# A change to a kernel

A Trainium2 kernel in raw Bass. Each change is traced through the code before it is run; then its result is given, and at the end why.

## The inputs

From the reference program:

~~~python
D_MODEL = 2048
BATCH = 1
SEQ = 256
DEPTH = 2
N_MIXERS = 2
N_S5 = (DEPTH + 1) // 2
N_DSA = DEPTH // 2
S5_GROUP = 16
S5_GROUPS = D_MODEL // S5_GROUP
S5_STATE = 64
DT_MIN = 0.001
DT_MAX = 0.1
N_HEADS = 16
HEAD_DIM = D_MODEL // N_HEADS
IDX_HEADS = 16
IDX_DIM = 64
TOPK_MAX = 256
Q_BLOCK = 128
ROPE_THETA = 10000.0
DSA_IN = 3 * D_MODEL + IDX_HEADS * IDX_DIM + IDX_HEADS + IDX_DIM
D_FF = ((8 * D_MODEL // 3 + 255) // 256) * 256
ALPHA = (2.0 * DEPTH) ** 0.25
BETA = (8.0 * DEPTH) ** -0.25
LN_EPS = 1e-5
kernel_name = "hybrid_s5_dsa_deepnorm_adaln"
_drawn_inputs = setup_inputs
def setup_inputs(seed: int = 0) -> dict:
    key = jax.random.key(seed)
    ks = jax.random.split(key, 24)
    f32 = jnp.float32
    D = D_MODEL
    def nrm(k, shape, scale):
        return jax.random.normal(k, shape, f32) * scale
    x = nrm(ks[0], (BATCH, SEQ, D), 1.0)
    c = nrm(ks[1], (BATCH, D), 1.0)
    positions = (jax.random.randint(ks[2], (BATCH, 1), 0, 4096) + jnp.arange(SEQ)[None, :]).astype(jnp.int32)
    ada_w = nrm(ks[3], (DEPTH, D, 6 * D), 0.1 * D ** -0.5)
    ada_b = nrm(ks[4], (DEPTH, 6 * D), 0.01)
    ln_g = 1.0 + nrm(ks[5], (DEPTH, 2, D), 0.02)
    ln_b = nrm(ks[6], (DEPTH, 2, D), 0.02)
    s5_in_w = nrm(ks[7], (N_S5, D, D), D ** -0.5)
    n_idx = jnp.arange(S5_STATE, dtype=f32)
    s5_a_re = -0.5 * jnp.exp(nrm(ks[8], (N_S5, S5_GROUPS, S5_STATE), 0.05))
    s5_a_im = math.pi * n_idx + nrm(ks[9], (N_S5, S5_GROUPS, S5_STATE), 0.05)
    s5_log_dt = jax.random.uniform(ks[10], (N_S5, S5_GROUPS), f32, math.log(DT_MIN), math.log(DT_MAX))
    s5_b_re = nrm(ks[11], (N_S5, S5_GROUPS, S5_STATE, S5_GROUP), (2 * S5_GROUP) ** -0.5)
    s5_b_im = nrm(ks[12], (N_S5, S5_GROUPS, S5_STATE, S5_GROUP), (2 * S5_GROUP) ** -0.5)
    s5_c_re = nrm(ks[13], (N_S5, S5_GROUPS, S5_GROUP, S5_STATE), S5_STATE ** -0.5)
    s5_c_im = nrm(ks[14], (N_S5, S5_GROUPS, S5_GROUP, S5_STATE), S5_STATE ** -0.5)
    s5_d = nrm(ks[15], (N_S5, D), 1.0)
    s5_glu_w = nrm(ks[16], (N_S5, D, 2 * D), D ** -0.5)
    s5_glu_w = s5_glu_w.at[:, :, :D].multiply(BETA)
    s5_glu_b = nrm(ks[17], (N_S5, 2 * D), 0.01)
    dsa_in_w = nrm(ks[18], (N_DSA, D, DSA_IN), D ** -0.5)
    dsa_out_w = nrm(ks[19], (N_DSA, D, D), BETA * D ** -0.5)
    ffn_w_in = nrm(ks[20], (DEPTH, D, 2 * D_FF), D ** -0.5)
    ffn_w_out = nrm(ks[21], (DEPTH, D_FF, D), BETA * D_FF ** -0.5)
    return {"x": x, "c": c, "positions": positions, "ada_w": ada_w, "ada_b": ada_b,
            "ln_g": ln_g, "ln_b": ln_b, "s5_in_w": s5_in_w, "s5_a_re": s5_a_re, "s5_a_im": s5_a_im,
            "s5_log_dt": s5_log_dt, "s5_b_re": s5_b_re, "s5_b_im": s5_b_im, "s5_c_re": s5_c_re,
            "s5_c_im": s5_c_im, "s5_d": s5_d, "s5_glu_w": s5_glu_w, "s5_glu_b": s5_glu_b,
            "dsa_in_w": dsa_in_w, "dsa_out_w": dsa_out_w, "ffn_w_in": ffn_w_in, "ffn_w_out": ffn_w_out}
def setup_inputs(seed=0):
    import zlib
    import numpy as np
    out = dict(_drawn_inputs(seed))
    spreads = {}
    factors = {'ada_b': 4.95,
     's5_a_re': 64.0,
     's5_a_im': 36.584,
     's5_log_dt': 37.856,
     's5_b_re': 48.496,
     's5_b_im': 51.208,
     's5_c_re': 49.584,
     's5_c_im': 49.576,
     's5_glu_b': 8.0}
    for name, (base, spread) in spreads.items():
        noise = np.random.default_rng([zlib.crc32(name.encode()), seed]).standard_normal(out[name].shape)
        drawn = base * np.exp(spread * noise) if base else spread * noise
        out[name] = __import__('jax').numpy.asarray(drawn.astype(out[name].dtype))
    for name, factor in factors.items():
        out[name] = (out[name] * factor).astype(out[name].dtype)
    return out
~~~

## The kernel

This version passes the check below. Parts that the changes do not touch are left out, as marked.

~~~python
from contextlib import ExitStack
import numpy as np
import concourse.bass as bass
from concourse import mybir
F32 = mybir.dt.float32
F32R = mybir.dt.float32r
I32 = mybir.dt.int32
ALU = mybir.AluOpType
ACT = mybir.ActivationFunctionType
AXX = mybir.AxisListType.X
ds = bass.ds
P = 128
SEQ = 256
TOK = SEQ // P
D = 2048
KT = D // P
DEPTH = 2
HEADS = 16
HD = D // HEADS
IDX_HEADS = 16
# ... lines 21 to 29 left out
NB = 512
# ... lines 31 to 33 left out
RING = 4
CW = 1024
HALVES = D // CW
AW = 512
AU = D // P
# ... lines 39 to 44 left out
EARLY = 2
# ... lines 46 to 50 left out
HALF = CHUNKS // 2
LEAD = 16
PIECES = ((0, 0), (1, 0), (0, HALF), (1, HALF))
# ... lines 54 to 64 left out
    for at, dim in ((0, HD), (HD // 2, IDX_DIM)):
# ... lines 66 to 72 left out
def build(nc, x, c, positions, ada_w, ada_b, ln_g, ln_b, s5_in_w, s5_a_re, s5_a_im, s5_log_dt, s5_b_re, s5_b_im,
          s5_c_re, s5_c_im, s5_d, s5_glu_w, s5_glu_b, dsa_in_w, dsa_out_w, ffn_w_in, ffn_w_out, consts, out):
    ctx = ExitStack()
    with ctx:
        K = 1024
# ... lines 78 to 82 left out
        for name, size in (("xz", 16 * K), ("aT_hi", 16 * K), ("aT_lo", 16 * K), ("w_raw", 16 * K), ("w_hi", 16 * K),
                           ("w_lo", 16 * K), ("hT_hi", 16 * K), ("hT_lo", 16 * K), ("growA", 8 * K), ("growB", 8 * K),
                           ("ada_raw", 16 * K), ("ada_acc", 4 * K), ("brow", 4 * K), ("lnrow", 8 * K), ("stgA", 4 * K),
                           ("stgB", 4 * K), ("uT", 16 * K), ("ident", 512), ("ones", 512), ("parT", 512),
                           ("sin", 768), ("cos", 768), ("modcol", 768), ("phase", 3 * K), ("small", 768),
                           ("more", 8 * K)):
            region(name, size)
        base = (nc.sbuf_base + 31) // 32 * 32
        ctx.enter_context(nc.sbuf_tensor("slab", [P, top[0] // 4], F32))
        def at(name, where, shape, dtype=F32, plus=0):
            return nc.alloc_sbuf_tensor_at(name, shape, dtype, offset=base + MAP[where] + plus)
        xz = at("xz", "xz", [P, TOK, D])
        hT_hi = at("hT_hi", "hT_hi", [P, KT, SEQ], F32R)
        hT_lo = at("hT_lo", "hT_lo", [P, KT, SEQ], F32R)
        aT_hi = at("aT_hi", "aT_hi", [P, KT, SEQ], F32R)
        aT_lo = at("aT_lo", "aT_lo", [P, KT, SEQ], F32R)
        w_raw = at("w_raw", "w_raw", [P, RING, UK, NB])
        w_hi = at("w_hi", "w_hi", [P, RING, UK, NB], F32R)
        w_lo = at("w_lo", "w_lo", [P, RING, UK, NB], F32R)
        w_hi_more = at("w_hi_more", "uT", [P, RING, UK, NB], F32R)
        w_lo_more = at("w_lo_more", "ada_raw", [P, RING, UK, NB], F32R)
        last_row = at("last_row", "hT_hi", [P, 4, 2, NB])
        grow = at("grow", "growA", [P, 2 * D])
        ada_raw = at("ada_raw", "ada_raw", [P, ARING, AW])
# ... lines 107 to 112 stand in the diff
        early_raw = [at("early_raw0", "growA", [P, 4, AW]), at("early_raw1", "more", [P, 4, AW])]
        early_acc = at("early_acc", "uT", [P, EARLY, AW], plus=12 * K)
        Ddiag = at("Ddiag", "more", [P, KT, P])
        gate_row = at("gate_row", "stgB", [P, NB])
        gate_bias = at("gate_bias", "stgB", [P, NB], plus=2 * K)
        lnrow = at("lnrow", "lnrow", [P, 2, 2, NB])
        glub = at("glub", "lnrow", [P, 2, NB])
        stg = [at("stgA", "stgA", [P, TOK, NB]), at("stgB", "stgB", [P, TOK, NB])]
        ident = at("ident", "ident", [P, P])
        ones = at("ones", "ones", [P, P], F32R)
# ... lines 123 to 125 left out
        modcol = at("modcol", "modcol", [P, 4 * DEPTH * KT])
        csil = at("csil", "small", [P, KT])
        dcol = at("dcol", "small", [P, KT], plus=64)
        scol = at("scol", "small", [P, KT], plus=128)
        bcol = at("bcol", "small", [P, KT], plus=192)
        stats = at("stats", "small", [P, TOK, 4, 6], plus=256)
        mv = at("mv", "small", [P, TOK, 2], plus=448)
        rstd = at("rstd", "small", [P, TOK, 2], plus=480)
        wic = at("wic", "small", [P, TOK, IDX_HEADS], plus=512)
        soft = at("soft", "small", [P, 4, 4], plus=640)
        uT = at("uT", "uT", [P, KT, SEQ])
        st = at("st", "w_hi", [P, CHUNKS, 2, 4, 2, 8])
        Btab = [[at(f"B{d}_{ri}_tab", w, [P, KT, P], plus=ri * 8 * K) for ri in range(2)] for d, w in ((0, "aT_hi"), (1, "aT_lo"))]
        Ctab = [[at(f"C{d}_{ri}_tab", "growB", [P, KT, P], plus=(2 * d + ri) * 8 * K) for ri in range(2)] for d in range(2)]
        K0 = at("K0", "lnrow", [P, KT, P])
        prod = at("prod", "phase", [P, 2, 2, 4, 2, 8])
        tmp = at("tmp", "phase", [P, 2, 4, 2, 8], plus=1024)
        square = at("square", "phase", [P, 3, PAIRS])
        lam1 = at("lam1", "phase", [P, 2, PAIRS], plus=1536)
        lam4 = at("lam4", "phase", [P, 2, 2, 4, 2, 8], plus=2048)
        Bnat = [at("Bnat_re", "w_hi", [P, STATE, GSIZE]), at("Bnat_im", "w_hi", [P, STATE, GSIZE], plus=4 * K)]
        Cnat = [at("Cnat_re", "w_hi", [P, KT, STATE], plus=8 * K), at("Cnat_im", "w_hi", [P, KT, STATE], plus=12 * K)]
        Bbar = [at("Bbar_re", "w_lo", [P, GSIZE, 2, STATE]), at("Bbar_im", "w_lo", [P, GSIZE, 2, STATE], plus=8 * K)]
        Btmp = [at("Btmp0", "aT_hi", [P, STATE, GSIZE]), at("Btmp1", "aT_hi", [P, STATE, GSIZE], plus=4 * K)]
        Bdiag = [at("Bdiag_re", "hT_hi", [P, PAIRS, 2, GSIZE]), at("Bdiag_im", "hT_hi", [P, PAIRS, 2, GSIZE], plus=8 * K)]
        Cmask = [at("Cmask_re", "hT_lo", [P, KT, 2, STATE]), at("Cmask_im", "hT_lo", [P, KT, 2, STATE], plus=8 * K)]
        BLdiag = [at("BLdiag_re", "w_lo", [P, PAIRS, 2, GSIZE]), at("BLdiag_im", "w_lo", [P, PAIRS, 2, GSIZE], plus=8 * K)]
        wide_tmp = [at("wide_tmp0", "w_hi", [P, PAIRS, 2 * GSIZE]), at("wide_tmp1", "w_hi", [P, PAIRS, 2 * GSIZE], plus=8 * K)]
        scratch = [0]
        def pre(name, shape, dtype=F32):
            t = at(name, "uT", shape, dtype, plus=scratch[0])
# ... lines 157 to 167 left out
        staged = [at(f"staged{n}", "uT", [P, 4, SEQ], plus=scratch[0] + n * 4 * K) for n in range(2)]
# ... lines 169 to 187 left out
        assert scratch[0] <= 16 * K
        qkT = at("qkT", "aT_hi", [P, 2 * HEADS, SEQ])
        v = at("v", "uT", [P, TOK, D])
        qiT = at("qiT", "lnrow", [P, IDX_HEADS // 2, SEQ])
        kiT = at("kiT", "phase", [P, SEQ], plus=2048)
        selb = at("selb", "phase", [P, TOK, SEQ])
        rt = at("rt", "phase", [P, NB])
        causal = at("causal", "stgB", [P, TOK, SEQ])
        score = at("score", "stgA", [P, 2, SEQ])
# ... lines 197 to 202 stand in the diff
                at("prob2", "phase", [P, SEQ], plus=2 * K), at("prob3", "sin", [P, SEQ])]
        PS = [ctx.enter_context(nc.psum_tensor("psA", [P, TOK, NB], F32)),
              ctx.enter_context(nc.psum_tensor("psB", [P, TOK, NB], F32))]
        T = ctx.enter_context(nc.psum_tensor("psT", [P, 2, NB], F32))
        M = ctx.enter_context(nc.psum_tensor("psM", [P, 2, NB], F32))
        keys = M[:, 0, SEQ:2 * SEQ].rearrange("p (t c) -> p t c", t=TOK)
        def sem(name):
            return ctx.enter_context(nc.semaphore(name))
        w_landed = [sem(f"w_landed{n}") for n in range(RING)]
        w_hi_ready, w_lo_ready, w_used = sem("w_hi_ready"), sem("w_lo_ready"), sem("w_used")
        ada_landed = [sem(f"ada_landed{n}") for n in range(ARING)]
        acc_split = sem("acc_split")
        ada_used, brow_landed, chunk_summed, chunk_stored = (sem("ada_used"), sem("brow_landed"), sem("chunk_summed"),
                                                          sem("chunk_stored"))
# ... lines 217 to 231 left out
        rec, y_full, gelu_done, g_hi, s5_done = (
            sem("rec"), sem("y_full"), sem("gelu_done"), sem("g_hi"), sem("s5_done"))
# ... lines 234 to 241 left out
        out_ready, out_landed = sem("out_ready"), sem("out_landed")
        class Run:
            def __init__(self, kind, n, w, col, row=0, units=KT // UK, layer=0, part=0, ada=(), dense=None, before=None):
                self.kind, self.n, self.w, self.row, self.units = kind, n, w, row, units
                self.col = col
                self.step = 2 * NB if col[1] - col[0] == NB else NB
                self.layer, self.part, self.before = layer, part, before
                self.ada, self.dense = list(ada), dense
                self.blocks = 1 if kind == "ki" else 2
# ... lines 251 to 262 stand in the diff
                         Run("z", 2, dsa_out_w[0], (0, NB), layer=1, part=2, ada=[(0, 1, 27)], before="attention")]
            done = 0
            for part, n in enumerate(parts):
                ada = [[[(1, 4, 5)], [], []], [[(1, 4, 28)], [], []]][layer][part]
                dense = [[None, (10, 5, 5, 0), (17, 4, 5, 0)], [None, None, None]][layer][part]
                z_ada = [[[(0, 2, 8)], [(0, 2, 15)], []], [[(0, 1, 31)], [], []]][layer][part]
                runs += [Run("ff", n, ffn_w_in[layer], (done * NB, D_FF + done * NB), layer=layer, part=part, ada=ada,
                             dense=dense, before="ln" if part == 0 else None),
                         Run("z", 2, ffn_w_out[layer], (0, NB), row=done * NB, units=2 * n, layer=layer, part=part,
                             ada=z_ada, dense=(21, 1, 13, 0) if (layer, part) == (0, 2) else None)]
                done += n
        attn_out_chunks = 27
        attn_out = next(r for r in runs if r.before == "attention")
        key_run = next(r for r in runs if r.kind == "ki")
        idx_run = next(r for r in runs if r.kind == "idx")
        READ_AT, WEIGH_AT = 5, 7
# ... lines 279 to 281 left out
        for r in runs:
            r.h0 = hs
            r.norm = norms
            if r.before in ("x", "ln"):
                r.hturn = turn
                turn += 4 if r.before == "x" else 4 * TOK
                hs += 4 if r.before == "x" else 4 * TOK
                norms += r.before == "ln"
            r.unit, r.turn, r.use, r.roped, r.aT0 = unit, turn, list(use), roped, aT_parts
            unit += r.per * r.n
            r.turns = {"u": 2, "rope": 2, "idx": 2, "ff": 1, "ki": 1}.get(r.kind, 0)
# ... lines 293 to 295 left out
            roped += r.n * r.blocks if r.kind in ("rope", "idx", "ki") else 0
            aT_parts += r.n if r.kind == "ff" else 0
        runs[-1].final = True
        UNITS, TURNS, NORMS = unit, turn, norms
        AHEAD = RING - 1
        def splits_last(r):
            return r is runs[-1] or runs[runs.index(r) + 1].before == "ln"
        def split(r, i, s):
            return (s == 1 and i == r.n - 1 and splits_last(r)) or (s == 0 and i == 0 and r.before == "ln")
        def next_of(r):
            return None if r is runs[-1] else runs[runs.index(r) + 1]
        slots, tenants, held = [], [], [-1] * (2 * RING)
        for r in runs:
            for i in range(r.n):
                for n in range(r.per):
                    slot = min(range(2 * RING if split(r, i, n // r.units) else RING), key=lambda k: (held[k], -k))
# ... lines 312 to 314 left out
        def high(u):
            return w_hi[:, slots[u]] if slots[u] < RING else w_hi_more[:, slots[u] - RING]
        def low(u):
            return w_lo[:, slots[u]] if slots[u] < RING else w_lo_more[:, slots[u] - RING]
        def key_flat(tile):
            return tile.rearrange("p k n -> p (k n)")[:, 0:KEY_K * KEY_W]
        def key_tile(tile):
            return key_flat(tile).rearrange("p (k n) -> p k n", n=KEY_W)
        def ready_at(sent, place, most, end):
            upto = sent
            while upto < end and upto < sent + most and tenants[upto] < place:
                upto += 1
            return range(sent, upto)
        def filled_to(r):
# ... lines 329 to 336 stand in the diff
            return sum(streamed(k)[3] is None for k in range(q))
        def ada_at(n, per):
            return [k for k in range(AU) if 1 + k * (per - 5) // AU == n]
        def ada_spread(r, i, n):
            c0, count, free, start = r.dense
            total = r.n * r.per - free - start
            return [divmod(e, AU) for e in range(count * AU) if start + e * total // (count * AU) == i * r.per + n]
        def ada_units(r, i, n):
            if r.dense:
                return [(r.dense[0] + c, k) for c, k in ada_spread(r, i, n)]
            q = chunk_of(r, i)
            return [(q, k) for k in ada_at(n, r.per)] if q is not None else []
        def ada_ended(r, i, n, later):
            if r.dense:
                at_ = i * r.per + n - later
                return [r.dense[0] + c for c, k in ada_spread(r, 0, at_) if k == AU - 1] if at_ >= 0 else []
            q = chunk_of(r, i)
            return [q] if q is not None and n == r.per - 5 + later else []
# ... lines 355 to 367 left out
        def col_tile(a):
            n = col_slot(a)[0]
            return col_raw[0][:, n] if n < RING else col_raw[n // 2 - 1][:, n % 2]
# ... lines 371 to 374 left out
        def ada_tile(q, k):
            if q < EARLY:
# ... lines 377 to 380 left out
        def heads_by(step):
            first = min(max(3 * (step - WEIGH_AT), 0), IDX_HEADS)
# ... lines 383 to 398 left out
        def closing(r, i):
            if i:
                return r, i - 1
            before = runs.index(r) - 1
# ... lines 403 to 410 left out
        def product(r, i, s):
            if r is s5_in and i + s == 0:
                return r.unit + crossed.index((r.units - 1, 0)) + 1
            return r.unit + i * r.per + (s + 1) * r.units
# ... lines 415 to 418 left out
        def _(sp):
            sp.dma_start(cst[:], consts).then_inc(in_landed, 16)
            sp.dma_start(cdn[0:KT], c.rearrange("b (t p) -> (b t) p", p=P)).then_inc(in_landed, 16)
            sp.dma_start(cdn[KT:2 * KT], s5_d.rearrange("b (t p) -> (b t) p", p=P)).then_inc(in_landed, 16)
            sp.dma_start(parn[0:64], ln_g.rearrange("i j (t p) -> (i j t) p", p=P)).then_inc(in_landed, 16)
            sp.dma_start(parn[64:128], ln_b.rearrange("i j (t p) -> (i j t) p", p=P)).then_inc(in_landed, 16)
            sp.dma_start(a_re[:], s5_a_re[0]).then_inc(in_landed, 16)
            sp.dma_start(a_im[:], s5_a_im[0]).then_inc(in_landed, 16)
            sp.dma_start(ldt[:], s5_log_dt[0].rearrange("(g o) -> g o", o=1)).then_inc(in_landed, 16)
            for row, c0 in ((0, 0), (32, 3 * D)):
                for layer in range(DEPTH):
                    sp.dma_start(biasn[64 * layer + row:64 * layer + row + 32],
                                 ada_b[layer, c0:c0 + 2 * D].rearrange("(a p) -> a p", p=P)).then_inc(bias_landed, 16)
            sp.dma_start(pos_i[:], positions.rearrange("b (a p) -> p (b a)", p=P), allow_slow_non_contiguous=True).then_inc(in_landed, 16)
            def ada_unit(q, k):
                chunk0, layer, c0, _, _ = streamed(q)
                u = q * AU + k
                if u >= ARING:
                    sp.wait_ge(ada_used, u - ARING + 1)
                sp.dma_start(ada_tile(q, k),
                             ada_w[layer, k * P:(k + 1) * P, c0 + (q - chunk0) * AW:c0 + (q - chunk0 + 1) * AW]
                             ).then_inc(ada_landed[k % ARING], 16)
            def col_unit(a):
                v, k, half = col_place(a)
                c0 = (D, 0, 2 * D, 4 * D, 3 * D)[v] + half * CW
                if col_tenant(a) >= 0:
                    sp.wait_ge(col_used, col_tenant(a) + 1)
                sp.dma_start(col_tile(a), ada_w[0, k * P:(k + 1) * P, c0:c0 + CW]).then_inc(col_landed[col_slot(a)[0]], 16)
            def w_unit(r, i, n):
# ... lines 448 to 452 left out
                if r is key_run:
                    row = r.row + k * KEY_K * P
                    sp.dma_start(key_tile(w_raw[:, slot]),
# ... lines 456 to 459 left out
                sp.dma_start(w_raw[:, slot], r.w[row:row + UK * P, col:col + NB].rearrange("(k p) n -> p k n", p=P)
                             ).then_inc(w_landed[slot], 16)
            sp.dma_start(Bnat[0][:], s5_b_re[0]).then_inc(b_landed, 16)
            sp.dma_start(Bnat[1][:], s5_b_im[0]).then_inc(b_landed, 16)
            for a in range(MIXED):
                col_unit(a)
                if a == 3:
                    for ri, src in ((0, s5_c_re), (1, s5_c_im)):
                        sp.dma_start(Cnat[ri][:], src[0].rearrange("(t g) q n -> (g q) t n", g=8)).then_inc(cm_landed, 16)
                if a == AU:
                    sp.dma_start(xz[:], x.rearrange("b (a p) d -> p (b a) d", p=P)).then_inc(x_landed, 16)
            for n in range(8):
                if n < RING:
                    sp.wait_ge(col_used, MIXED - CRING + n + 1)
                else:
                    sp.wait_ge(w_lo_ready, n - RING + 1)
                w_unit(s5_in, 0, n)
                for a in range(MIXED + sum(beside[:max(0, n - 1)]), MIXED + sum(beside[:n])):
                    col_unit(a)
            for r in runs:
                if r is glu:
                    sp.wait_ge(w_lo_ready, glu.unit)
                    sp.wait_ge(ada_used, EARLY * AU)
                    for a in range(FRONT, COLS):
                        col_unit(a)
                for i in range(r.n):
                    q = chunk_of(r, i)
                    for n in range(r.per):
                        u = r.unit + i * r.per + n
                        if r is glu and i == 0 and n < RING:
                            sp.wait_ge(col_used, glu_after(n))
                        elif r is glu and i == 0 and n == r.units - 1:
                            sp.wait_ge(w_lo_ready, u - RING + 2)
                        elif u >= 8 and not (r is glu and i == 0 and n == r.units):
                            sp.wait_ge(w_lo_ready, u - RING + 1)
                        if u >= 8:
                            w_unit(r, i, n)
                        if r.dense and i * r.per + n >= 2:
# ... lines 498 to 514 stand in the diff
                sp.wait_ge(out_ready, n + 1)
                sp.dma_start(out.rearrange("b (a p) d -> p (b a) d", p=P)[:, t, chunk * NB:(chunk + 1) * NB],
                             xz[:, t, chunk * NB:(chunk + 1) * NB]).then_inc(out_landed, 16)
            sp.wait_ge(out_landed, 16 * 4 * TOK)
        @block.gpsimd
        def _(pool):
            nc.gpsimd.memset(ident[:], 0.0).then_inc(const_ready, 1)
            nc.gpsimd.memset(ones[:].bitcast(F32), 1.0).then_inc(constants, 1)
            pool.wait_ge(const_ready, 1)
            nc.gpsimd.affine_select(out=ident[:], in_=ident[:], compare_op=ALU.not_equal, fill=1.0, base=0,
# ... lines 525 to 527 left out
            def load_brow(q):
                chunk0, layer, c0, gate, _ = streamed(q)
                if gate is None:
                    return
                if q:
                    pool.wait_ge(chunk_stored, q)
                c0 += (q - chunk0) * AW
                pool.dma_start(brow[:], ada_b[layer:layer + 1, c0:c0 + AW].to_broadcast([P, AW])).then_inc(brow_landed, 16)
            def load_rows(norm, chunk):
                if 4 * norm + chunk >= 2:
                    pool.wait_ge(row_used, 4 * norm + chunk - 1)
                for which, src in ((0, ln_g), (1, ln_b)):
                    pool.dma_start(lnrow[:, chunk % 2, which],
                                   src[norm // 2, norm % 2:norm % 2 + 1, chunk * NB:(chunk + 1) * NB].to_broadcast([P, NB])
                                   ).then_inc(rows_landed[chunk % 2], 16)
            for r in runs:
                if r.before == "ln":
                    if r.norm == 0:
                        pool.wait_ge(ps_free[1], glu.use[1] + glu.n)
# ... lines 547 to 549 left out
                        load_rows(r.norm, chunk)
                if r is glu:
                    pool.wait_ge(col_used, FRONT + 1)
                    for j in range(4):
                        pool.dma_start(gate_bias[32 * j:32 * j + 32], ada_b[0:1, 2 * D + j * NB:2 * D + (j + 1) * NB].to_broadcast([32, NB])
                                       ).then_inc(gbias_landed, 16)
                    pool.wait_ge(y_full, len(PIECES))
                if r.kind == "v":
                    pool.wait_ge(T_full, r.turn)
                    nc.gpsimd.memset(causal[:], 1.0).then_inc(const_ready, 1)
# ... lines 560 to 570 stand in the diff
                    if r.kind == "glu":
                        pool.wait_ge(ps_free[1], r.use[1] + i)
# ... lines 573 to 578 stand in the diff
                for chunk in range(4):
                    pool.dma_start(last_row[:, chunk, which],
                                   src[NORMS // 2, NORMS % 2:NORMS % 2 + 1, chunk * NB:(chunk + 1) * NB].to_broadcast([P, NB])
                                   ).then_inc(last_landed, 16)
        @block.scalar
        def _(act):
            sent = [0]
            def hi_unit(u):
                act.wait_ge(w_landed[u % RING], (u // RING + 1) * 16)
                if tenants[u] >= 0:
                    act.wait_ge(w_used, tenants[u] + 1)
                elif slots[u] >= RING:
                    act.wait_ge(s5_done, 8)
                if key_run.unit <= u < key_run.unit + key_run.per:
                    nc.scalar.activation(key_flat(high(u)), key_flat(w_raw[:, u % RING]), ACT.Copy).then_inc(w_hi_ready, 1)
                else:
                    nc.scalar.activation(high(u), w_raw[:, u % RING], ACT.Copy).then_inc(w_hi_ready, 1)
# ... lines 596 to 606 left out
            nc.scalar.activation(modcol[:], T[:, 0, 2 * P:3 * P], ACT.Copy).then_inc(bias_ready, 1)
# ... lines 608 to 617 left out
            def read_row(half):
                act.wait_ge(col_used, (half + 1) * VUNITS)
                nc.scalar.activation(front_row[:, half], M[:, 0], ACT.Copy).then_inc(rows_read, 1)
# ... lines 621 to 695 left out
            def gelu(n):
                act.wait_ge(y_full, n + 2)
# ... lines 698 to 709 left out
            def s5():
                act.wait_ge(w_used, glu.unit)
# ... lines 712 to 716 left out
                act.wait_ge(ada_used, EARLY * AU)
# ... lines 718 to 727 left out
                nc.scalar.activation(late_row[:], M[:, 1], ACT.Copy).then_inc(rows_read, 1)
                act.wait_ge(y_full, 2)
# ... lines 730 to 745 left out
            def attention():
                A = TOK * HEADS
                for a in range(A + 3):
# ... lines 749 to 760 left out
                    if a >= 6 and a % 4 == 2:
# ... lines 762 to 764 left out
                        nc.scalar.activation(hT_hi[:, h:h + 4, t * P:(t + 1) * P],
                                             M[:, g % 2].rearrange("p (h t) -> p h t", t=P), ACT.Copy).then_inc(o_hi, 1)
            def finish(r, i, s):
                if r.kind in ("u", "v") or (r.kind == "ff" and s == 0):
                    act.wait_ge(w_used, product(r, i, s))
# ... lines 770 to 779 left out
                if r.kind == "ki":
                    act.wait_ge(w_used, product(r, 0, 0))
                    nc.scalar.activation(kiT[0:r.width], M[0:r.width, 0, 0:SEQ], ACT.Copy).then_inc(key_raw, 1)
            def turned(r, i, s):
                if r.kind == "u":
                    if i + s == 2:
                        act.wait_ge(chunk_summed, EARLY)
# ... lines 787 to 797 left out
            for r in runs:
# ... lines 799 to 814 left out
                for i in range(r is s5_in, r.n):
                    u = r.unit + i * r.per
                    last = closing(r, i)
                    for n in range(r.per):
# ... lines 819 to 830 left out
                        if r.kind == "v":
                            relu_heads(i * r.per + n)
# ... lines 833 to 836 left out
                elif closes(r):
# ... lines 838 to 840 left out
        def _(vec):
            V = nc.vector
            chain = [0]
            def link(ins):
                chain[0] += 1
                ins.then_inc(dve, 1)
                vec.wait_ge(dve, chain[0])
            sent = [0]
            def lo_unit(u):
                vec.wait_ge(w_hi_ready, u + 1)
                if key_run.unit <= u < key_run.unit + key_run.per:
                    V.tensor_tensor(key_flat(low(u)), key_flat(w_raw[:, u % RING]), key_flat(high(u)).bitcast(F32), ALU.subtract
                                    ).then_inc(w_lo_ready, 1)
                else:
                    V.tensor_tensor(low(u), w_raw[:, u % RING], high(u).bitcast(F32), ALU.subtract).then_inc(w_lo_ready, 1)
                sent[0] = u + 1
            def lo_to(place, most, end):
                for u in ready_at(sent[0], place, most, end):
                    lo_unit(u)
            def ada_unit(q, k):
                u = q * AU + k
                vec.wait_ge(ada_landed[k % ARING], 16 * (u // ARING + 1))
                if k == 0:
                    if q > 1:
                        vec.wait_ge(chunk_summed, q - 1)
                    V.tensor_scalar(ada_sum(q), ada_tile(q, 0), csil[:, 0:1], None, ALU.mult).then_inc(ada_used, 1)
                else:
# ... lines 868 to 874 stand in the diff
                    link(V.tensor_copy(acc_hi[:], ada_acc[:, q % 2]))
                    V.tensor_tensor(acc_lo[q % 2][:], ada_acc[:, q % 2], acc_hi[:].bitcast(F32), ALU.subtract).then_inc(acc_split, 1)
            def store_chunk(q):
                chunk0, _, _, gate, column = streamed(q)
                vec.wait_ge(chunk_summed, q + 1)
                if gate is not None:
                    vec.wait_ge(brow_landed, (q - not_gates(q) + 1) * 16)
                    c = gate * D + (q - chunk0) * AW
                    V.scalar_tensor_tensor(out=grow[:, c:c + AW], in0=M[:, 1], scalar=1.0,
# ... lines 884 to 890 stand in the diff
                col = modcol[:, 3 * KT:4 * KT].rearrange("p (j b) -> p j b", b=4)
                V.tensor_tensor(col, col, M[:, 1].rearrange("p (b j r) -> p j b r", b=4, r=32)[:, :, :, 0], ALU.add
                                ).then_inc(cols_added, 1)
            def front_columns(half):
                vec.wait_ge(rows_turned, half + 1)
                turned = M[:, 1].rearrange("p (b j r) -> p j b r", b=4, r=32)[:, :, :, 0]
                at_ = slice(half * KT // 2, (half + 1) * KT // 2)
                for v, c in ((0, KT), (1, 0)):
                    col = modcol[:, c + half * KT // 2:c + (half + 1) * KT // 2].rearrange("p (j b) -> p j b", b=4)
                    V.tensor_tensor(col, col, turned[:, 2 * v:2 * v + 2], ALU.add).then_inc(cols_added, 1)
                vec.wait_ge(cols_added, 2 * half + 2)
                V.tensor_scalar(scol[:, at_], modcol[:, KT + half * KT // 2:KT + (half + 1) * KT // 2], 1.0, None, ALU.add)
                V.tensor_copy(bcol[:, at_], modcol[:, half * KT // 2:(half + 1) * KT // 2]).then_inc(scale_ready, 1)
# ... lines 904 to 914 left out
            link(V.tensor_scalar(turns[:], turns[:], ROUND, None, ALU.add))
            link(V.tensor_scalar(turns[:], turns[:], -ROUND, None, ALU.add))
            for part in (C1, C2, C3):
                link(V.scalar_tensor_tensor(out=ang[:], in0=turns[:], scalar=-part, in1=ang[:], op0=ALU.mult, op1=ALU.add))
            LIM = 3.1415925
            link(V.tensor_scalar(turns[:], ang[:], LIM, -LIM, ALU.min, ALU.max))
            link(V.tensor_scalar(ang[:], turns[:], TWO_PI / 4, None, ALU.add))
            link(V.tensor_scalar(quarter[:], ang[:], LIM, -TWO_PI, ALU.is_gt, ALU.mult))
            link(V.tensor_tensor(quarter[:], quarter[:], ang[:], ALU.add))
# ... lines 924 to 929 left out
            V.tensor_scalar(num[:], lam[0][:], -1.0, None, ALU.add)
# ... lines 931 to 1007 left out
            def masked(n):
                vec.wait_ge(pe_prep, 28 + n)
                V.tensor_tensor(K0[:, 4 * n:4 * n + 4], PS[n % 2][:, n // 2 % 2].rearrange("p (j m) -> p j m", m=P),
                                cst[:, 98:98 + P].unsqueeze(1).to_broadcast([P, 4, P]), ALU.mult).then_inc(dve_prep, 1)
            vec.wait_ge(act_prep, 13)
            times_lam(pairs(Ctab[1][0], False), pairs(Ctab[1][1], False), [pairs(c, False) for c in Ctab[0]], False, masked).then_inc(dve_prep, 1)
            def make_scale(r):
# ... lines 1015 to 1019 left out
                V.tensor_tensor(bcol[:], bcol[:], shift, ALU.add).then_inc(scale_ready, 1)
            def moments(norm, t):
                link(V.bn_aggr(mv[:, t], stats[:, t]))
                V.tensor_scalar(rstd[:, t, 0:1], mv[:, t, 1:2], LN_EPS, None, ALU.add).then_inc(var_ready, 1)
# ... lines 1024 to 1039 left out
            def half_finish(r, norm, t):
                if t == 0:
                    vec.wait_ge(half_full, norm + 1)
                else:
                    vec.wait_ge(w_used, product(r, r.n - 1, 1))
                full = r.use[1] + r.n
                other = glub[:, 1] if r.kind == "glu" else grow[:, (0 if r is attn_out else D) + D - NB:(0 if r is attn_out else D) + D]
                ins = V.tensor_tensor(stg[1][:, t], PS[1][:, t], other, ALU.add if r.kind == "glu" else ALU.mult)
# ... lines 1048 to 1062 left out
            def ending(t):
# ... lines 1064 to 1069 left out
                for chunk in range(4):
                    part = xz[:, t, chunk * NB:(chunk + 1) * NB]
                    V.scalar_tensor_tensor(out=part, in0=part, scalar=rstd[:, t, 1:2], in1=last_row[:, chunk, 1],
                                           op0=ALU.mult, op1=ALU.add).then_inc(out_ready, 1)
# ... lines 1074 to 1131 left out
            def states(slot):
                now, before = streams(slot), streams(slot - 1) if slot else []
                for j, (h, f) in enumerate(now):
                    c = slot + 1 - LEAD * h
                    if c > 1:
                        vec.wait_ge(rec, 6 * (slot - 1) + (5 + j if len(before) and before[j] == (h, f) else 6))
# ... lines 1138 to 1142 left out
                for j, (h, f) in enumerate(now):
                    vec.wait_ge(rec, 6 * slot + j + 1)
                    V.tensor_tensor(tmp[:, h, :, :, f], prod[:, :, h, :, 0, f].rearrange("p w g f -> p g w f"),
                                    prod[:, :, h, :, 1, f].rearrange("p w g f -> p g w f"), ALU.add).then_inc(rec, 1)
                for j, (h, f) in enumerate(now):
# ... lines 1148 to 1150 left out
                    V.tensor_tensor(state, tmp[:, h, :, :, f], state, ALU.add).then_inc(rec, 1)
# ... lines 1152 to 1155 left out
            def s5():
# ... lines 1157 to 1172 left out
                vec.wait_ge(y_full, 2)
# ... lines 1174 to 1184 left out
            def rope(r, i, s, heads, half, table):
                vec.wait_ge(w_used, product(r, i, s))
# ... lines 1187 to 1214 left out
            def weigh(n):
# ... lines 1216 to 1220 left out
                else:
                    vec.wait_ge(idx_read, n)
                    V.scalar_tensor_tensor(out=score[:, 0, 0:N], in0=relu[:, n % 2, 0:N], scalar=wic[:, t, h:h + 1],
                                           in1=score[:, 0, 0:N], op0=ALU.mult, op1=ALU.add).then_inc(idx_read, 1)
# ... lines 1225 to 1263 left out
            def attention():
# ... lines 1265 to 1271 left out
                for a in range(A + 2):
                    if a >= 9 and a % 4 == 1:
                        o_lo((a - 9) // 4)
                    if a < A:
# ... lines 1276 to 1280 left out
                        V.scalar_tensor_tensor(out=logit[:, a % 4, 0:N], in0=PS[a % 2][:, a // 2 % 2, 0:N], scalar=HD ** -0.5,
                                               in1=selb[:, t, 0:N], op0=ALU.mult, op1=ALU.add).then_inc(lg_read, 1)
# ... lines 1283 to 1288 left out
                    if 1 <= a <= A:
                        b = a - 1
                        vec.wait_ge(lg_read, b + 1)
                        V.reduce_max(soft[:, b % 4, 1:2], logit[:, b % 4, 0:(b // HEADS + 1) * P], AXX, negate=True).then_inc(lg_ready, 1)
# ... lines 1293 to 1299 left out
            def finish(r, i, s):
                full = r.use[s] + i + 1
                if r.kind == "z":
                    vec.wait_ge(w_used, product(r, i, s))
# ... lines 1304 to 1313 left out
                if r.kind == "glu":
                    vec.wait_ge(w_used, product(r, i, s))
# ... lines 1316 to 1327 left out
                if r.kind == "ff" and s == 1:
                    vec.wait_ge(ps_free[0], r.use[0] + i + 1)
                    vec.wait_ge(w_used, product(r, i, 1))
                    V.tensor_tensor(stg[1][:], stg[0][:], PS[1][:], ALU.mult).then_inc(ps_free[1], 1)
                if r.kind in ("rope", "idx"):
                    heads, half, table = (4, 64, "h") if r.kind == "rope" else (8, 32, "i")
                    rope(r, i, s, heads, half, table).then_inc(rope_ready, 1)
# ... lines 1335 to 1340 left out
            for r in runs:
# ... lines 1342 to 1358 left out
                for i in range(r is s5_in, r.n):
                    u = r.unit + i * r.per
                    last = closing(r, i)
                    for n in range(r.per):
# ... lines 1363 to 1369 left out
                        if r.before == "ln" and i == 0 and n in (9, 11, 13, 15):
                            affine(r.norm, (n - 9) // 2, ALPHA)
                        if r is glu and i == 0 and n == 4:
                            add_columns()
                        for c, kk in ada_units(r, i, n):
                            ada_unit(c, kk)
                        for c in ada_ended(r, i, n, 4):
                            store_chunk(c)
                        if r.kind == "v":
                            indexer(i * r.per + n)
                        if n == 3 and last:
                            turned(*last, last[0].blocks - 1)
                        if r.kind == "glu" and n == r.units + 2:
# ... lines 1383 to 1385 left out
                elif closes(r):
# ... lines 1387 to 1389 left out
        def _(pe):
            MM = nc.tensor.matmul
            def turn_T(full, wait, src):
                for sem_, value in wait:
                    pe.wait_ge(sem_, value)
                if full > 1:
                    pe.wait_ge(T_free, full - 1)
                for t in range(TOK):
                    for j in range(4):
                        ins = nc.tensor.transpose(T[:, j // 2, (j % 2) * SEQ + t * P:(j % 2) * SEQ + (t + 1) * P],
                                                  src(t, j), ident[:])
                ins.then_inc(T_full, 1)
            def sum_chunk(q):
                if q:
# ... lines 1404 to 1411 stand in the diff
                    pe.wait_ge(ada_used, (q + 1) * AU)
                    for j in range(AW // P):
                        ins = MM(M[:, 1, j:j + 1], ada_sum(q)[:, j * P:(j + 1) * P], ones[:, 0:1].bitcast(F32), start=True, stop=True)
                ins.then_inc(chunk_summed, 1)
            def col_units(first, end):
                for a in range(first, end, HALVES):
                    v, k, _ = col_place(a)
                    if a < FRONT:
                        if a == VUNITS:
# ... lines 1421 to 1423 left out
                        for w in range(2):
                            for b in range(2):
                                row = 32 * (2 * w + b)
                                ins = MM(M[row:row + 32, 0], csil[:, k:k + 1].to_broadcast([P, 32]),
                                         col_tile(a + w)[:, b * NB:(b + 1) * NB], start=k == 0, stop=k == AU - 1)
# ... lines 1429 to 1434 left out
                    for half in range(HALVES):
                        for b in range(2):
                            row = 32 * (2 * half + b)
                            ins = MM(M[row:row + 32, v % 2], csil[:, k:k + 1].to_broadcast([P, 32]),
                                     col_tile(a + half)[:, b * NB:(b + 1) * NB], start=k == 0, stop=k == AU - 1)
                        ins.then_inc(col_used, 1)
            def turn_row(v, bank, row):
                pe.wait_ge(rows_read, v + 1)
                for b in range(4):
                    ins = nc.tensor.transpose(bank[:, b * P:(b + 1) * P], row[:, b * P:(b + 1) * P], ident[:])
# ... lines 1445 to 1447 left out
            def half_turn(r, t, g):
                pe.wait_ge(xn_ready, 4 * TOK * r.norm + 4 * t + g + 1)
                pe.wait_ge(T_free, r.hturn + max(0, 4 * t + g - 1))
                for j in range(4):
                    ins = nc.tensor.transpose(T[:, g % 2, j * P:(j + 1) * P], xz[:, t, g * NB + j * P:g * NB + (j + 1) * P], ident[:])
# ... lines 1453 to 1458 left out
            nc.tensor.transpose(T[:, 0, P:2 * P], parn[:], ident[:]).then_inc(pe_prep, 1)
# ... lines 1460 to 1462 left out
            nc.tensor.transpose(T[:, 1, 0:P], lam_twice[0][:].rearrange("p a n -> p (a n)"), ident[:]).then_inc(pe_prep, 1)
            nc.tensor.transpose(T[:, 1, P:2 * P], lam_twice[1][:].rearrange("p a n -> p (a n)"), ident[:]).then_inc(pe_prep, 1)
# ... lines 1465 to 1510 left out
            def crossing():
                pe.wait_ge(act_prep, 29)
                for n in range(s5_in.per):
# ... lines 1514 to 1527 left out
                    ins.then_inc(w_used, 1)
            def inputs(n):
                pe.wait_ge(T_free, s5_in.turn + min(4, n // 2 + 1 if n != 1 else 4))
                if n == 1:
                    pe.wait_ge(chunk_stored, EARLY)
# ... lines 1533 to 1555 left out
            def outputs_inside(n):
                half, c0 = PIECES[n]
                per = 4 if half else 2
# ... lines 1559 to 1563 left out
            def outputs(n, between, pairs):
                half, c0 = PIECES[n]
                per = 4 if half else 2
# ... lines 1567 to 1577 left out
                ins.then_inc(y_full, 1)
            def s5():
# ... lines 1580 to 1699 left out
            def across(r):
# ... lines 1701 to 1703 left out
                for t in range(TOK):
                    for k in range(r.units):
# ... lines 1706 to 1710 left out
                        if t == 1:
                            ins.then_inc(w_used, 1)
# ... lines 1713 to 1717 left out
                for t in range(TOK):
                    for k in range(new.units):
# ... lines 1720 to 1728 left out
                        if t == 1:
                            ins.then_inc(w_used, 1)
            for r in runs:
# ... lines 1732 to 1737 left out
                for i in range(r is s5_in, r.n):
                    u = r.unit + i * r.per
                    last = closing(r, i)
                    for n in range(r.per):
# ... lines 1742 to 1764 left out
                        ins.then_inc(w_used, 1)
# ... lines 1766 to 1794 left out
~~~

## The check

Each version is built for the chip and then run in the instruction-level simulator with its race detector on. The run must end, and the outputs must be finite and agree with the reference within bounds. A version can fail by a data race, a semaphore race, a deadlock, NaN or inf, wrong values, a read of memory that it has not written, or a refusal by the build. The simulator fills memory that was never written with NaN and refuses most reads of bytes that still belong to an earlier tile. The race detector takes semaphore waits and drains, with what follows from them, as order. Queue order serves between TensorE's matmuls and transposes, except in the row-tile case below; on another engine it does not order a compute instruction's write after an earlier compute instruction's read, whatever the distance. It also counts as data races, when nothing orders them, two engines on one PSUM bank and 32-partition quadrant, reads included; two matmuls from different row tiles of one tiling mode into one bank and quadrant; and two Pool instructions in which different Q7 cores both read or both write the same 16 partitions, the cores being counted from each operand's start partition. A wait on an engine's compute instruction covers its earlier compute instructions. Most reads of SBUF or PSUM bytes last written under another tensor's name are refused, padding included.

## Change 1, to the kernel above

~~~diff
--- before.py
+++ after.py
@@ -107,6 +107,7 @@
         ada_acc = at("ada_acc", "ada_acc", [P, 2, AW])
         brow = at("brow", "brow", [P, AW])
         acc_hi = at("acc_hi", "brow", [P, AW], F32R, plus=2 * K)
+        diagonal = at("diagonal", "brow", [P, AW // P, P], plus=2 * K)
         acc_lo = [at(f"acc_lo{n}", "ada_acc", [P, AW], F32R, plus=n * 2 * K) for n in range(2)]
         col_raw = [at("col_raw0", "w_raw", [P, 4, CW]), at("col_raw1", "growA", [P, 2, CW]), at("col_raw2", "stgA", [P, 2, CW])]
         late_row = at("late_row", "stgB", [P, NB])
@@ -197,6 +198,7 @@
         relu = at("relu", "stgA", [P, 2, SEQ], plus=2 * K)
         off = at("off", "stgB", [P, TOK, SEQ], plus=2 * K)
         best = at("best", "small", [P, 8], plus=704)
+        picked = at("picked", "small", [P, AW // P], plus=736)
         logit = at("logit", "stgA", [P, 4, SEQ])
         probT = at("probT", "stgB", [P, 2, SEQ])
         prob = [at("prob0", "stgB", [P, SEQ], plus=2 * K), at("prob1", "stgB", [P, SEQ], plus=3 * K),
@@ -251,12 +253,12 @@
                 self.per = self.blocks * units
                 self.width = IDX_HEADS + IDX_DIM if kind == "ki" else NB
         s5_in = Run("u", 2, s5_in_w[0], (0, NB), dense=(0, EARLY, 4, 10), before="x")
-        glu = Run("glu", 4, s5_glu_w[0], (D, 0), ada=[(0, 3, 2)], before="s5")
+        glu = Run("glu", 4, s5_glu_w[0], (D, 0), dense=(EARLY, 3, 4, 8), before="s5")
         runs = [s5_in, glu]
         parts = [4, 4, 3]
         for layer in range(DEPTH):
             if layer == 1:
-                runs += [Run("rope", 4, dsa_in_w[0], (0, NB), layer=1, ada=[(1, 4, 22)], before="ln"),
+                runs += [Run("rope", 4, dsa_in_w[0], (0, NB), layer=1, dense=(22, 3, 4, 19), before="ln"),
                          Run("idx", 1, dsa_in_w[0], (3 * D, 3 * D + NB), layer=1, ada=[(0, 1, 25)]),
                          Run("ki", 1, dsa_in_w[0], (3 * D + IDX_HEADS * IDX_DIM, 0), units=KT // KEY_K, layer=1),
                          Run("v", 2, dsa_in_w[0], (2 * D, 2 * D + NB), layer=1, dense=(26, 1, 6, 0)),
@@ -329,8 +331,6 @@
             return r.unit + r.n * r.per if r is s5_in or splits_last(r) else UNITS
         def chunk_of(r, i):
             return next((q + i - a for a, b, q in r.ada if a <= i < b), None)
-        def rows_to(q):
-            return sum(streamed(k)[3] is not None for k in range(q + 1))
         def streamed(q):
             return next(e for e in reversed(STREAM) if e[0] <= q)
         def not_gates(q):
@@ -498,17 +498,16 @@
                             for q_, k in ada_units(r, 0, i * r.per + n - 2):
                                 if q_ + k == 0:
                                     sp.wait_ge(col_used, FRONT)
+                                if r is glu and (q_, k) == (EARLY, 0):
+                                    sp.wait_ge(y_full, len(PIECES))
+                                if r.before == "ln" and (q_, k) == (r.dense[0], 0):
+                                    sp.wait_ge(w_used, product(r, 0, 0))
                                 ada_unit(q_, k)
                         if q is not None:
-                            first = r is glu and i == 0
-                            if first and n == RING:
-                                sp.wait_ge(y_full, len(PIECES))
                             if i == 1 and n == 0 and r.before == "ln":
                                 sp.wait_ge(w_used, product(r, 0, 0))
                             for k in range(AU):
-                                if k in ada_at(n, r.per) and not (first and n < RING):
-                                    ada_unit(q, k)
-                                elif first and n == RING and any(k in ada_at(m, r.per) for m in range(RING)):
+                                if k in ada_at(n, r.per):
                                     ada_unit(q, k)
             for n in range(4 * TOK):
                 t, chunk = divmod(n, 4)
@@ -560,11 +559,11 @@
                     pool.wait_ge(const_ready, 2)
                     nc.gpsimd.affine_select(out=causal[:], in_=causal[:], compare_op=ALU.is_ge, fill=0.0, base=0,
                                             pattern=[[P, TOK], [-1, SEQ]], channel_multiplier=1).then_inc(constants, 1)
-                if r.dense:
+                if r.dense and r is not glu:
                     for q in range(r.dense[0], r.dense[0] + r.dense[1]):
                         load_brow(q)
                     continue
-                if not r.ada and r.kind != "glu":
+                if not r.ada and r is not glu:
                     continue
                 for i in range(r.n):
                     q = chunk_of(r, i)
@@ -573,6 +572,9 @@
                         for which, c0 in ((0, D), (1, 0)):
                             pool.dma_start(glub[:, which], s5_glu_b[0:1, c0 + i * NB:c0 + (i + 1) * NB].to_broadcast([P, NB])).then_inc(glub_landed, 16)
                     if q is not None:
+                        load_brow(q)
+                if r is glu:
+                    for q in range(r.dense[0], r.dense[0] + r.dense[1]):
                         load_brow(q)
             pool.wait_ge(w_used, runs[-1].unit)
             for which, src in ((0, ln_g), (1, ln_b)):
@@ -868,7 +870,7 @@
                     vec.wait_ge(ada_used, u)
                     V.scalar_tensor_tensor(out=ada_sum(q), in0=ada_tile(q, k), scalar=csil[:, k:k + 1],
                                            in1=ada_sum(q), op0=ALU.mult, op1=ALU.add).then_inc(ada_used, 1)
-                if k == AU - 1 and streamed(q)[3] is not None:
+                if k == AU - 1 and q >= EARLY:
                     vec.wait_ge(ada_used, u + 1)
                     if q:
                         vec.wait_ge(chunk_summed, q)
@@ -884,7 +886,12 @@
                                            in1=brow[:], op0=ALU.add, op1=ALU.add).then_inc(chunk_stored, 1)
                 else:
                     c = column + (q - chunk0) * (AW // P)
-                    V.tensor_tensor(modcol[:, c:c + AW // P], modcol[:, c:c + AW // P], M[:, 1, 0:AW // P], ALU.add
+                    if q >= EARLY:
+                        link(V.tensor_tensor(diagonal[:], M[:, 1].rearrange("p (j c) -> p j c", c=P),
+                                             ident[:].unsqueeze(1).to_broadcast([P, AW // P, P]), ALU.mult))
+                        link(V.reduce_sum(picked[:], diagonal[:], AXX))
+                    V.tensor_tensor(modcol[:, c:c + AW // P], modcol[:, c:c + AW // P],
+                                    picked[:] if q >= EARLY else M[:, 1, 0:AW // P], ALU.add
                                     ).then_inc(chunk_stored, 1)
             def add_columns():
                 vec.wait_ge(rows_turned, 3)
@@ -1404,8 +1411,8 @@
                     pe.wait_ge(chunk_stored, q)
                 if q in (0, EARLY):
                     pe.wait_ge(cols_added, 5 if q else 4)
-                if streamed(q)[3] is not None:
-                    pe.wait_ge(acc_split, rows_to(q))
+                if q >= EARLY:
+                    pe.wait_ge(acc_split, q - EARLY + 1)
                     MM(M[:, 1], ones[:], acc_hi[:], start=True, stop=False)
                     ins = MM(M[:, 1], ones[:], acc_lo[q % 2][:], start=False, stop=True)
                 else:
~~~

### Trace

1. The hunks, in order.
 - `diagonal`: new tensor on `brow`+2K, 4·128·4 = 2 KiB, on the bytes of `acc_hi`.
 - `picked`: 16 bytes at `small`+736.
 - `glu`: `ada=[(0, 3, 2)]` becomes `dense=(EARLY, 3, 4, 8)`. `rope` becomes `dense=(22, 3, 4, 19)`.
 - `rows_to` goes.
 - SP: the `y_full` wait moves to ada unit (2,0), and a `w_used` wait sits at the first dense unit of an "ln" run.
 - Pool: glu's `load_brow` calls follow its glub loads.
 - DVE: the hi/lo split is done for every q >= 2; `store_chunk` takes a diagonal of `M[:, 1]`.
 - PE: `sum_chunk` uses the ones matmuls for every q >= 2 and waits `acc_split` q-1.

2. The arithmetic of the new column path. `MM(M[:, 1], ones[:], acc_hi[:])` and the `acc_lo` matmul put the partition sum of column n on every partition m. modcol[p, c+j] must be sum[128j+p], which is M[p, 1, 128j+p]. `diagonal` is M times `ident` broadcast over j, shape [128,4,128]. `reduce_sum` over X yields [128,4]. Only one PSUM input is used, and on DVE. 512 fp32 columns are one bank, with `start=True` then `start=False`. The values are right.

3. Does `diagonal` destroy an `acc_hi` that PE still needs? `store_chunk(q)` waits `chunk_summed` q+1, incremented on the second matmul, so sum q is over. `acc_hi` of q+1 must be written after that store. UK is 2 (16 KiB = 4·UK·512·4), so units = 8 and per = 16. For glu total = 64-4-8 = 52 and the position is 8 + e·52//48. Chunk ends: e=15 at 24, e=31 at 41, e=47 at 58. Stores four later for the first two: 28, 45. 28 precedes 41 and 45 precedes 58. For rope total = 41: ends 31, 45, 59 and stores 35, 49, 63. Every store of rope falls inside its run and before the next split. The reduce is linked, so a later `acc_hi` write follows it.

4. `picked`: `best` ends at 704+32 = 736, and 736+16 = 752 is within 768. The final add reads it and increments `chunk_stored`; PE waits for that before the next sum, and the next store waits `chunk_summed`. The write after read is ordered.

5. `acc_split` counts: chunk 2 gives the first increment, and `q - EARLY + 1` = 1 is waited; chunk 31 waits 30. Consistent. `acc_lo` lies on `ada_acc` half q%2, and chunk q+2 starts only after `chunk_summed` q+1. Closed.

6. Can Pool's later `load_brow` block DVE? STREAM is left out. A vector spans D/AW = 4 chunks, chunks 0 and 1 are column chunks, so 2 and 3 most likely are too; chunk 4 may be a gate. Pool's glub load for i=3 waits `ps_free[1]` of block 2, which DVE releases when it closes block 2 in early i=3 as far as the printed loops show. Nothing circular appears.

7. SP's moved `y_full` wait. SP issues unit e two positions late: unit (2,0) at position 10. Weight units 5 to 9 now go before `y_full` 4. They touch only `w_raw`, each after `w_lo_ready` of the slot's previous unit, and slots 0 to 3 were opened by `glu_after`. Position 8 has no wait, but position 7 waits u-RING+2, the same value. No new overlap here.

8. Who else owns `ada_raw`? `w_lo_more = at("w_lo_more", "ada_raw", [P, RING, UK, NB], F32R)` covers all 16 KiB of it. `split(r, i, s)` is true for s == 1, i == n-1 when `splits_last(r)`. The run after glu is the layer-0 "ff" with `before="ln"`, so `splits_last(glu)` holds. Glu's positions 56 to 63 therefore choose among 8 slots. `held` is -1 for slots 4 to 7 and the key is (held, -k), so positions 56, 57, 58, 59 take slots 7, 6, 5, 4. `low(56)` is `w_lo_more[:, 3]`, bytes 12K to 16K of `ada_raw`.

9. Are glu's ada units finished by then? Before the change, blocks 0 to 2 carried them and block 3 was clear. Now chunk 4 has k=12 at 8+47 = 55, k=13 at 56, k=14 at 57, k=15 at 58. With AW = 512 a tile is 2 KiB; ARING is left out, but 16 KiB suggests 8. Tiles 6 and 7, for k=14 and 15, are bytes 12K to 16K, precisely `low(56)`. A smaller ARING would move the clash to slots 5 and 4. The existing z run ahead of rope has free = 13: its last unit is at 15·19//16 = 17, before its split half at 24. Glu's free of 4 has no such margin.

10. What orders the two writers? SP issues k=14 at position 59 after `w_lo_ready` through position 55 and `ada_used` of k=6 (position 49). Neither covers lo_unit(56). DVE's `lo_unit` waits only `w_hi_ready`; ACT's `hi_unit`, with tenant -1 and slot >= RING, waits `s5_done` 8 and w_landed. Neither waits for `ada_landed` or `ada_used` of chunk 4. DVE's lo units run ahead of their place. So the DMA into tile 6 and the DVE write of `low(56)` have no order, and PE's read of `low(56)` has none against the DMA either. The Trainium skill on DMA leaves only the completion semaphore for ordering such a transfer. On top of that, the bytes change name between a write and its read.

11. Rope for the same question: its split units are positions 0 to 7. SP waits `product(r, 0, 0)`, 8 units used, before chunk 22's first unit. The run after rope is idx, with no split last half. Closed.

12. Weighing: the column arithmetic and the `acc_hi`/`diagonal` sharing hold. Glu's last ada tiles meet `w_lo_more` in the same bytes, with a DMA write and DVE and PE accesses unordered. A stale-name read (G) or wrong values could follow from the same overlap, but the unordered pair exists on every schedule, so a data race is the forecast.

Verdict before the run: it fails with a data race (chance of passing: 5 in 100).

### Result

The version failed with a data race.

~~~text
RaceCondition: Single-core race (core 0)
WRITE(ada_raw_61) without proper synchronization with prior op WRITE(w_lo_more_58) which is DVE instruction #1178, but this WRITE is only synchronized with DVE instructions through #1177. The current op is SDMA packets on HWDGE queue of SP (qSPDynamicHW) engines 0,1,2,3,4,5,6,7,8,9,10,11,12,13,14,15 (#316 on engine 0).
Prior Instruction I-8648 : DVE TensorTensor wait:S[w_hi_ready]>=89 out=[dt.float32r@w_lo_more_58_set+3072:[[4096, 128], [1, 1024]]] in=[dt.float32@w_raw_54_set:[[4096, 128], [1, 1024]], dt.float32@w_hi_more_57_set+3072:[[4096, 128], [1, 1024]]] op=AluOpType.subtract  update:S[w_lo_ready]++1
Current Instruction I-782 :  SP DMACopy wait:S[ada_used]>=71 out=[dt.float32@ada_raw_61_set+3072:[[4096, 128], [1, 512]]] in=[dt.float32@in_ada_w_set+22030336:[[12288, 128], [1, 512]]] queue=qSPDynamicHW mode=Copy oob_is_err=True cce_op=AluOpType.bypass single_packet=False ant_dge_precooked=True  update:S[ada_landed6]+=16
~~~

## Trying a fix

Steps 8 to 10 found this: `ada_raw_61` is chunk 4's k=14 (u=78, `ada_used>=71`), `w_lo_more_58` glu position 56. With free 20, chunk 4 ends at 43 and stores at 47; its `load_brow` must then precede block 3's glub wait.

~~~diff
--- before.py
+++ after.py
@@ -254,5 +254,5 @@
                 self.width = IDX_HEADS + IDX_DIM if kind == "ki" else NB
         s5_in = Run("u", 2, s5_in_w[0], (0, NB), dense=(0, EARLY, 4, 10), before="x")
-        glu = Run("glu", 4, s5_glu_w[0], (D, 0), dense=(EARLY, 3, 4, 8), before="s5")
+        glu = Run("glu", 4, s5_glu_w[0], (D, 0), dense=(EARLY, 3, 20, 8), before="s5")
         runs = [s5_in, glu]
         parts = [4, 4, 3]
@@ -574,7 +574,6 @@
                     if q is not None:
                         load_brow(q)
-                if r is glu:
-                    for q in range(r.dense[0], r.dense[0] + r.dense[1]):
-                        load_brow(q)
+                    if r is glu and i < r.dense[1]:
+                        load_brow(r.dense[0] + i)
             pool.wait_ge(w_used, runs[-1].unit)
             for which, src in ((0, ln_g), (1, ln_b)):
~~~

Glu's total becomes 36: chunk ends at 19, 31, 43, stores at 23, 35, 47, each before the next split. DVE waits for the last `ada_used` at 43, while `low(56)` likely comes no earlier than 51, since unit 55 needs the slot of 51. Loading chunk 4's row after block 2's glub avoids a deadlock at its store. The unprinted schedule of M and the never-reached later stores, with `picked` and rope's spread, remain the risk. Chance of passing: 77 in 100.

The patched version passed the check.

The run confirms that ending glu's stream at position 43 cures the race; the patched version was not run on a chip. It gives up 16 of the 52 positions of the spread. The `load_brow` hunk was not tested alone: "must then precede block 3's glub wait" is unproven, since it guesses from left-out lines that chunk 4 is a gate and when block 2 is freed. Position 51 for `low(56)` is a guess of the same kind.

## Why change 1 failed

The rule comes from the message and the code: a DMA into bytes that DVE also writes under another name must be ordered with that write by semaphore waits, in either direction. Either the DMA is issued after a wait that covers the write and the reads of what it wrote, or the write comes after a wait for the DMA's completion and after the last use of the tile. The patch takes the second way: DVE waits `ada_landed` for the last tile at position 43, ahead of its write of `low(56)`. SP's `w_lo_ready` wait trails its own position by `RING`: at position 59, where it issues k=14, the wait covers the units through position 55, one short of position 56. Before the change, `ada=[(0, 3, 2)]` ended the last tile at position 43, and block 3 carried none.

A chip would likely be harmed too (not run): the Trainium skill on DMA leaves only completion semaphores as order, and the DMA can overwrite low weights that PE still has to read.

The trace in hindsight. The forecast was right; steps 8 to 10 decided it. Step 7 is false: "Weight units 5 to 9 now go before `y_full` 4"; `w_unit` stands before the wait in position 10, so it is 5 to 10. Step 9 is false: "15·19//16 = 17, before its split half at 24"; that run has units 6 and 24 positions, so total 11, last unit at 15·11//16 = 10, split half at 18. Its conclusion stands. Step 9 guessed ARING 8; the wait 71 for unit 78 confirms it. Step 6 guessed at STREAM, and step 10's run-ahead rests on left-out lines. The patched version settles the new column arithmetic, `diagonal` and `picked` in the simulator, and lacks the stale-name hazard of this overlap.

To carry over. When a streaming schedule is stretched over a run, compute the issue position of its last DMAs and compare it with the first use of every tensor laid over the same ring, such as the extra weight slots of a split last half.
